# A change to a kernel

A Trainium2 kernel in Tile. Each change is traced through the code before it is run; then its result is given, and at the end why.

## The inputs

From the reference program:

~~~python
D_MODEL = 1024
BATCH = 1
SEQ = 1024
DEPTH = 2
GRID_W = 64
CTX_LEN = 256
N_EVEN = (DEPTH + 1) // 2
N_ODD = DEPTH // 2
NORM_EPS = 1e-6
CONV_WIDTH = D_MODEL // 2
CONV_TAPS = 3
RWKV_HEAD = 64
RWKV_HEADS = (D_MODEL // 2) // RWKV_HEAD
RWKV_WIDTH = RWKV_HEADS * RWKV_HEAD
DECAY_LORA = 64
ICLR_LORA = 64
RWKV_GN_EPS = 64e-5
A_COLS = 4 * CONV_WIDTH
RWKV_SHIFT_COLS = 3 * RWKV_WIDTH + DECAY_LORA + ICLR_LORA
RWKV_SPLITS = (RWKV_WIDTH, 2 * RWKV_WIDTH, 3 * RWKV_WIDTH, 3 * RWKV_WIDTH + DECAY_LORA)
EV_PROJ = A_COLS + RWKV_SHIFT_COLS + RWKV_WIDTH
EV_MIX = CONV_WIDTH + RWKV_WIDTH
MLA_HEADS = 8
QK_NOPE = 128
QK_ROPE = 64
V_HEAD = 128
Q_LORA = 384
KV_LORA = 256
MLA_WIDTH = MLA_HEADS * V_HEAD
Z_OFF = Q_LORA + KV_LORA + QK_ROPE
OD_PROJ = Z_OFF + MLA_WIDTH
SM_SCALE = (QK_NOPE + QK_ROPE) ** -0.5
ROPE_THETA = 10000.0
ROPE_PAIRS = QK_ROPE // 4
Q_BLOCK = 128
kernel_name = 'hybrid_conv_rwkv7_mla_prefix_dit'
_first_inputs = setup_inputs
~~~

The reference program's inputs, by name, type and shape:

~~~text
x: float32 [1, 1024, 1024]
c: float32 [1, 1024]
ctx: float32 [1, 256, 1024]
c_ctx: float32 [1024]
ada_w: float32 [2, 1024, 3072]
ada_b: float32 [2, 3072]
norm_w: float32 [2, 1024]
ev_w_in: float32 [1, 1024, 4224]
ev_conv_w: float32 [1, 3, 512]
ev_mu: float32 [1, 1664]
ev_k_k: float32 [1, 512]
ev_k_a: float32 [1, 512]
ev_w0: float32 [1, 2, 512]
ev_w2: float32 [1, 2, 64, 512]
ev_a0: float32 [1, 2, 512]
ev_a2: float32 [1, 2, 64, 512]
ev_r_k: float32 [1, 8, 64]
ev_lnx_w: float32 [1, 512]
ev_lnx_b: float32 [1, 512]
ev_w_out: float32 [1, 1024, 1024]
od_w_in: float32 [1, 1024, 1728]
od_q_a_norm: float32 [1, 384]
od_kv_a_norm: float32 [1, 256]
od_w_qb: float32 [1, 384, 1536]
od_w_kvb: float32 [1, 256, 2048]
od_gq_nope: float32 [1, 128]
od_gq_rope: float32 [1, 64]
od_gk_nope: float32 [1, 128]
od_gk_rope: float32 [1, 64]
od_w_o: float32 [1, 1024, 1024]
~~~

## The kernel

This version passes the check below. Parts that the changes do not touch are left out, as marked.

~~~python
import math
from contextlib import ExitStack
import numpy as np
import concourse.bass as bass
import concourse.tile as tile
from concourse import mybir
F32 = mybir.dt.float32
F32R = mybir.dt.float32r
I32 = mybir.dt.int32
AF = mybir.ActivationFunctionType
ALU = mybir.AluOpType
ET = mybir.EngineType
PSUM = bass.MemoryType.PSUM
DRAM = bass.MemoryType.DRAM
P = 128
D = 1024
KT = 8
NCTX = 256
NLAT = 1024
T = NCTX + NLAT
NT = T // P
C = 64
NCH = T // C
NCC = NCTX // C
# ... lines 25 to 41 left out
STEPS = (list(range(NCH)), list(range(NCC - 1, -1, -1)) + list(range(NCH - 1, NCC - 1, -1)))
def build(ctx, tc, I, out, dbg=None):
    nc = tc.nc
    V, S, G, TE, SY = nc.vector, nc.scalar, nc.gpsimd, nc.tensor, nc.sync
    dbg = dbg or {}
    def f(t):
        return t.bitcast(F32)
    def dump(name, t):
        if name in dbg:
            SY.dma_start(out=dbg[name], in_=f(t))
    dram = ctx.enter_context(tc.tile_pool(name="dram", bufs=1, space=DRAM))
    const = ctx.enter_context(tc.tile_pool(name="const", bufs=1))
    rkv_d = [dram.tile([P, 4, T], F32, name=f"rkv_d{j}") for j in range(4)]
    mix_d = [dram.tile([P, 4, T], F32, name=f"mix_d{i}") for i in range(2)]
    zb_d, bon_d = (dram.tile([P, 4, T], F32, name=n) for n in ("zb_d", "bon_d"))
    y_d = dram.tile([5, P, 4, 4, C], F32, name="y_d")
# ... lines 58 to 64 stand in the diff
    bt_d = [dram.tile([2, 2, NCH, 32, 32], F32, name=f"bt_d{j}") for j in range(4)]
    cst = const.tile([P, NCST], F32, name="cst")
    vec = const.tile([P, NVEC], F32, name="vec")
    cT = const.tile([P, KT, 2], F32, name="cT")
    SY.dma_start(out=cT, in_=I["cT"])
    SY.dma_start(out=cst, in_=I["cst"])
    SY.dma_start(out=vec, in_=I["vec"])
    def vc(name, i=0, n=1):
        s = _VEC[name][0] + i
        return vec[:, s:s + n]
    def cc(name):
        s, n = _CST[name]
        return cst[:, s:s + n]
    ident, bones, sel = cc("ident"), cc("bones"), cc("sel")
    mask = cc("mask")
    ones = const.tile([P, P], F32, name="ones")
# ... lines 81 to 84 left out
    S.activation(sc, cT, AF.Tanh, scale=0.5)
    V.tensor_scalar(sc, sc, 0.5, 0.5, op0=ALU.mult, op1=ALU.add)
    V.tensor_tensor(sc, sc, cT, op=ALU.mult)
# ... lines 88 to 103 left out
    def rsqrt_steps(pool, y, v, shape, tag):
        t = pool.tile(shape, F32, tag=tag + "_t", name=tag + "_t") if pool else tag
        V.tensor_scalar(y.bitcast(I32), v.bitcast(I32), 1, None, op0=ALU.logical_shift_right)
# ... lines 107 to 112 left out
    def split(H, L, x, eng=V):
        S.copy(H, x)
        eng.tensor_tensor(L, x, f(H), op=ALU.subtract)
    adas = [const.tile([P, 24, 2], F32, name=f"ada{l}") for l in range(2)]
    gsc = [const.tile([P, KT, 2], F32, name=f"gsc{l}") for l in range(2)]
    def ada(l, part, wpool, pspool, wt, pst, cw, wb=1, dma=SY, ahead=None, ep=None):
# ... lines 119 to 123 left out
        for n in range(0, D, cw):
# ... lines 125 to 127 left out
            for kt in range(KT):
                g = kt % 4
                TE.matmul(ps[32 * g:32 * g + 32, 0:cw], scp[:, kt, :], w[:, kt, :], start=kt < 4, stop=kt >= 4,
                          tile_position=(0, 32 * g))
# ... lines 132 to 136 left out
            for m in range(nm):
                TE.matmul(ps[:, m, :], ev[:, m * P:(m + 1) * P], sel, start=True, stop=True)
            c0 = part * 8 + n // P
            V.tensor_tensor(adas[l][:, c0:c0 + nm, :].rearrange("p m s -> p s m"), ps.rearrange("p m s -> p s m"),
                            vc("adab", l * 24 + c0, nm).unsqueeze(1).broadcast_to([P, 2, nm]), op=ALU.add)
            if part == 1:
                V.scalar_tensor_tensor(gsc[l][:, c0 - 8:c0 - 8 + nm].rearrange("p m s -> p s m"),
                                       adas[l][:, c0:c0 + nm].rearrange("p m s -> p s m"), 1.0,
                                       vc("norm", l * 8 + c0 - 8, nm).unsqueeze(1).broadcast_to([P, 2, nm]),
# ... lines 146 to 153 left out
    def rms_steps(pool, pspool, sq, w, n=D, st=None, b=None, dgs=4):
        nt = w // P
        rows = sq.shape[0]
        if st is None:
            st = pspool.tile([P, 8], F32, tag="rbc", name="rst")
        for i in range(nt):
            TE.matmul(st[:, i:i + 1], sq[:, i * P:(i + 1) * P], ones[0:rows, 0:1], start=True, stop=True)
# ... lines 161 to 165 left out
        V.tensor_tensor(dg, ident.unsqueeze(1).broadcast_to([P, nt, P]), y[:, :nt].unsqueeze(2).broadcast_to([P, nt, P]),
# ... lines 167 to 170 left out
        TE.matmul(b[:, :w], ones, dg.rearrange("p a b -> p (a b)"), start=True, stop=True)
# ... lines 172 to 174 left out
    def squares(pool, acc, x, first, eng):
        sq = pool.tile([P, 2, 256], F32, tag="sq", name="sq")
        S.activation(sq, x, AF.Square)
        if first:
            eng.tensor_tensor(acc, sq[:, 0], sq[:, 1], op=ALU.add)
        else:
            eng.tensor_tensor(sq[:, 0], sq[:, 0], sq[:, 1], op=ALU.add)
            eng.tensor_tensor(acc, acc, sq[:, 0], op=ALU.add)
    def finished(pool, pspool, l, H, L, xs, acc, n0):
# ... lines 184 to 186 left out
        for i, x in enumerate(xs):
            V.tensor_tensor(x, x, bc.unsqueeze(1).broadcast_to([P, 2, 256]), op=ALU.mult)
            for e in range(2):
                kt = 2 * i + e
                g, b = gsc[l][:, kt, s:s + 1], adas[l][:, kt, s:s + 1]
                if e:
                    S.activation(x[:, e], x[:, e], AF.Identity, scale=g, bias=b)
# ... lines 194 to 198 left out
    def weights(pool, src, shape, tag, bufs=1, raw=None, size=None, dma=SY, eng=V):
        n = shape[1] * shape[2]
        w = pool.tile([P, size or n], F32, tag=raw or tag + "r", name=tag + "r", bufs=bufs)
        w = w[:, :n].rearrange("p (a b) -> p a b", a=shape[1])
        dma.dma_start(out=w, in_=src)
        def parts():
            wh = pool.tile(shape, F32R, tag=tag + "h", name=tag + "h")
            wl = pool.tile(shape, F32R, tag=tag + "l", name=tag + "l")
            split(wh, wl, w, eng)
            return wh, wl
        return parts
    def gemm3(ps, WH, WL, XH, XL, n):
        q = 0
        for kt in range(n):
            for w, x in ((WH, XH), (WH, XL), (WL, XH)):
                TE.matmul(ps, w(kt), x(kt), start=q == 0, stop=q == 3 * n - 1)
                q += 1
    hs = (slice(0, 64), slice(64, 128))
    pe = const.tile([P, 2, NCH, 4], F32, name="pe")
    ch0 = ExitStack()
    hp = ch0.enter_context(tc.tile_pool(name="h0", bufs=1, side="left"))
    H = hp.tile([P, KT, T], F32R, name="h0H")
    L = hp.tile([P, KT, T], F32R, name="h0L")
    c0 = ExitStack()
    pp = c0.enter_context(tc.tile_pool(name="pad", bufs=1, side="left"))
    ep = c0.enter_context(tc.tile_pool(name="e0p", bufs=1, side="left"))
    wp = c0.enter_context(tc.tile_pool(name="w0p", bufs=2, side="left"))
    pps = c0.enter_context(tc.tile_pool(name="p0ps", bufs=2, space=PSUM))
    psd = c0.enter_context(tc.tile_pool(name="d0ps", bufs=1, space=PSUM))
    order = [12, 4, 0, 8, 5, 1, 9, 13, 17, 18, 19, 20, 6, 2, 10, 14, 7, 3, 11, 21, 22, 23, 24, 15, 25, 26, 27, 28, 16, 29, 30, 31, 32]
    raw, cur = [], []
    def fetch(dma=S):
        if order:
            raw.append(weights(wp, I["w_in"][order.pop(0)], [P, KT, P], "w", dma=dma))
    def fetched():
        if raw:
            cur.append(raw.pop(0)())
    pads = []
    for i in range(2):
        t = pp.tile([P, T + 3], F32, name=f"pad{i}")
        pads.append(t)
# ... lines 240 to 247 left out
    psb = c0.enter_context(tc.tile_pool(name="prps", bufs=2, space=PSUM))
    psa = c0.enter_context(tc.tile_pool(name="psA", bufs=2, space=PSUM))
    psm = c0.enter_context(tc.tile_pool(name="psM", bufs=1, space=PSUM))
    with ExitStack() as c2:
        x2 = c2.enter_context(tc.tile_pool(name="x0b", bufs=2, side="right"))
        wad = c2.enter_context(tc.tile_pool(name="x0w", bufs=1, side="right"))
        c2.enter_context(tc.manual_schedule(engines={ET.PE, ET.DVE, ET.Pool}))
        xs = []
        for n0 in range(0, T, 256):
            x = x2.tile([P, KT, 256], F32, tag="x", name="x", bufs=5)
            SY.dma_start(out=x, in_=I["xT"][:, :, n0:n0 + 256])
            xs.append([x[:, i:i + 2] for i in range(0, KT, 2)])
# ... lines 260 to 264 left out
        for i in range(4):
            for e in range(2):
                ws[e].append(wad.tile([P, KT, 256], F32, tag="adaw", name="adaw", bufs=4))
# ... lines 268 to 274 left out
        for n, x in enumerate(xs):
            acc = accs[:, 2 * (n % 2):2 * (n % 2) + 2]
            sqs = []
            for i, t in enumerate(x):
                sqs.append(pads[i % 2][:, i // 2 * 512:i // 2 * 512 + 512].rearrange("p (a b) -> p a b", a=2))
# ... lines 280 to 283 left out
            for i in range(2):
                TE.matmul(st[:, 2 * n + i:2 * n + i + 1], acc[:, 0, i * P:(i + 1) * P], ones[:, 0:1], start=True, stop=True)
# ... lines 286 to 290 left out
        for n, t in enumerate(bank3):
            w = 4 if n < 2 else 2
            dg = pads[n % 2][:, n // 2 * 512:n // 2 * 512 + w * P].rearrange("p (a b) -> p a b", b=P)
            V.tensor_tensor(dg, ident.unsqueeze(1).broadcast_to([P, w, P]),
                            y[:, 4 * n:4 * n + w].unsqueeze(2).broadcast_to([P, w, P]), op=ALU.mult)
            TE.matmul(t[:, 0:w * P], ones, dg.rearrange("p a b -> p (a b)"), start=True, stop=True)
# ... lines 297 to 302 left out
        first = [[pps.tile([P, 512], F32, tag="p", name="p"), pps.tile([P, 512], F32, tag="p", name="p"),
# ... lines 304 to 306 left out
        def product(x, i, g):
            (wh, wl), ps, (n0, n1) = firsts[x], first[x][g], GROUPS[g]
            for kt in (2 * i, 2 * i + 1):
                for e, (w, h) in enumerate(((wh, H), (wh, L), (wl, H))):
                    TE.matmul(ps[:, :n1 - n0], w[:, kt, :], h[:, kt, n0:n1], start=kt + e == 0, stop=kt + e == 9)
        for i in range(4):
            rest = []
            for n, x in enumerate(xs):
# ... lines 315 to 317 left out
                for e in range(2):
# ... lines 319 to 321 left out
                    if n in MDA:
                        S.activation(h[:, e], t, AF.Identity, bias=b)
                        rest.append((V.scalar_tensor_tensor, (lo[:, e], t, b, f(h[:, e])), dict(op0=ALU.add, op1=ALU.subtract)))
                    else:
                        S.activation(t, t, AF.Identity, bias=b)
# ... lines 327 to 334 left out
                if i == 0 and n == SPLIT:
                    fetched()
                    firsts.append(cur.pop())
# ... lines 338 to 353 left out
    def pad_pieces(n0, n1):
        r = []
        for a, b, o in ((n0, min(n1, NCTX), 1), (max(n0, NCTX), n1, 2)):
            if a < b:
                r.append((a + o, a - n0, b - a))
        return r
    more = steps(*(ada(l, part, wp, psd, "ar", "d", P, dma=S) for l, part in ((0, 2), (1, 1), (1, 0), (1, 2))))
    def project(m):
        if first:
            if len(first) == 1:
                fetch()
            for ps, (n0, n1) in zip(first.pop(0), GROUPS):
# ... lines 366 to 368 left out
        for x, (n0, n1) in enumerate(GROUPS):
            ps = pps.tile([P, 512], F32, tag="p", name="p")
            for kt in range(KT):
                for e, (w, h) in enumerate(((wh, H), (wh, L), (wl, H))):
                    TE.matmul(ps[:, :n1 - n0], w[:, kt, :], h[:, kt, n0:n1], start=kt + e == 0, stop=kt + e == KT + 1)
# ... lines 374 to 406 left out
                n0, n1, ps = part
                for a, o, w in pad_pieces(n0, n1):
                    V.tensor_tensor(g[:, a - 1:a - 1 + w], ps[:, o:o + w], g[:, a - 1:a - 1 + w], op=ALU.mult)
            yield
        for part in project(20 + j * 4):
            if part:
                n0, n1, ps = part
                z = silu_ps(ps, n1 - n0)
                for a, o, w in pad_pieces(n0, n1):
                    V.scalar_tensor_tensor(z[:, o:o + w], z[:, o:o + w], 0.5, g[:, a - 1:a - 1 + w], op0=ALU.mult, op1=ALU.mult)
                (G if j == 3 else SY).dma_start(out=mix_d[0][:, j, n0:n1], in_=z)
            yield
    def zb(j):
        for part in project(13 + j):
            if part:
# ... lines 422 to 431 stand in the diff
        scanm = cc("scan")
        NB, N = 4, 256
        wl = lp.tile([P, T], F32R, name="wl")
        al = lp.tile([P, T], F32R, name="al")
        w2h, w2l = (lp.tile([P, 2, 2, P], F32R, name=n) for n in ("w2h", "w2l"))
        G.tensor_copy(w2l[64:128].rearrange("p a b c -> p (a b c)"), dv[64:128, 56:57].broadcast_to([64, 4 * P]))
        w2s = []
        Es = [bp.tile([P, NB, C + 1], F32, name=f"E{i}") for i in range(2)]
        for i in range(2):
            G.memset(Es[i][:, :, 0:1], 1.0)
        ready, done, turn = set(), [0] * 4, [0]
        def spare():
            turn[0] += 1
            if turn[0] % 2:
                return psm.tile([P, 512], F32, tag="m", name="m")
            return psd.tile([P, 512], F32, tag="d", name="m")
        LAG = 4
        def shifted(i):
# ... lines 450 to 476 left out
            if e == 1:
# ... lines 478 to 481 left out
                for n0, n1 in GROUPS:
# ... lines 483 to 485 left out
                    TE.matmul(ps[:, :n1 - n0], bones, sq[:, n0:n1], start=True, stop=True)
# ... lines 487 to 491 left out
            if e == 2:
                vt = ep.tile([P, T + 1], F32, tag="eb", name="vt")[:, 0:T].rearrange("p (m i) -> p m i", i=P)
                for m0 in range(0, NT, 4):
                    n = min(4, NT - m0)
                    ps = spare().rearrange("p (a b) -> p a b", b=P)
                    for m in range(n):
                        TE.transpose(ps[:, m, :], o[:, (m0 + m) * P:(m0 + m + 1) * P], ident)
# ... lines 499 to 501 left out
                for b in range(2):
                    for h in range(2):
                        SY.dma_start(out=v_d.rearrange("c p j w -> p c j w")[hs[h], b::2, j, :], in_=vt[hs[b], :, hs[h]])
# ... lines 505 to 512 left out
        cs = ExitStack()
# ... lines 514 to 516 left out
        def load_x(j, q):
            xs.append(bp.tile([P, 4, N], F32, tag="x", name="x", bufs=2))
            SY.dma_start(out=xs[-1], in_=rkv_d[j][:, :, q * N:q * N + N])
        def load_w2(j):
            w = lp.tile([P, 2, P], F32, tag="w2", name="w2")
            for e in range(2):
                SY.dma_start(out=w[hs[e]], in_=I["wa2"][e][:, :, j * P:(j + 1) * P])
            w2s.append(w)
        def split_w2():
            w = w2s.pop()
            for e in range(2):
                for h in range(2):
                    S.copy(w2h[hs[h], e], w[hs[e]])
                V.tensor_tensor(w2l[0:64, e], w[hs[e]], f(w2h[hs[e], e]), op=ALU.subtract)
        def unit(j, q):
            n0, c0 = q * N, q * NB
            bks, BKs, ARs = {}, {}, {}
            def decays(d):
# ... lines 535 to 539 left out
                for e, w in enumerate((wl, al)):
                    TE.matmul(ps[:, e], w2h[:, e, d, :], w[:, n0:n0 + N], start=True, stop=False)
                    TE.matmul(ps[:, e], w2l[:, e, d, :], w[:, n0:n0 + N], start=False, stop=True)
# ... lines 543 to 547 left out
                bk = bp.tile([P, NB, 2, C], F32, tag="bk", name="bk", bufs=2)
                S.activation(bk[:, :, 0], c3(t2), AF.Copy, bias=-0.5, scale=-0.5)
                S.activation(rev(bk[:, :, 1]), c3(t2), AF.Identity, bias=omhka[:, j:j + 1], scale=hka[:, j:j + 1])
                S.activation(E[:, :, 1:C + 1], c3(t1), AF.Exp, scale=-0.5 * KAPPA)
                S.activation(t1, t1, AF.Exp, scale=0.5 * KAPPA)
                S.copy(pe[:, d, c0:c0 + NB, j], E[:, :, C])
                bks[d] = bk, t1
            def operands(d):
# ... lines 556 to 561 left out
                AR = bp.tile([P, NB, 2, C], F32, tag="AR", name="AR", bufs=2)
                V.tensor_tensor(AR[:, :, 0], a, E[:, :, 0:C], op=ALU.mult)
                V.tensor_tensor(AR[:, :, 1], r, rev(E[:, :, 1:C + 1]), op=ALU.mult)
                V.tensor_tensor(bk[:, :, 0], bk[:, :, 0], a, op=ALU.mult)
                V.tensor_tensor(bk[:, :, 1], bk[:, :, 1], c3(x[:, 2]), op=ALU.mult)
                BK = bp.tile([P, NB, 2, C], F32, tag="BK", name="BK", bufs=2)
# ... lines 568 to 570 left out
                else:
                    V.tensor_tensor(BK, bk, c3(t1).unsqueeze(2).broadcast_to([P, NB, 2, C]), op=ALU.mult)
                BKs[d], ARs[d] = BK, AR
                if d:
                    kds = x[:, 2]
                    V.tensor_tensor(c3(kds), bks[0][0][:, :, 1], bks[1][0][:, :, 1], op=ALU.add)
                    V.scalar_tensor_tensor(kds, kds, vc("r_k", j), x[:, 1], op0=ALU.mult, op1=ALU.mult)
            def chunks(d):
                BK, AR = BKs[d], ARs[d]
                M = bp.tile([P, NB, 2, 3, C], F32, tag="M", name="M", bufs=2)
                pa = [psa.tile([P, NB, 2, C], F32, tag="A", name="A") for _ in range(2)]
                for c in range(NB):
                    for h in range(2):
                        TE.matmul(pa[h][:, c], BK[hs[h], c], AR[hs[h], c], start=True, stop=True, tile_position=(64 * h, 0))
                for h in range(2):
                    V.tensor_tensor(M[:, :, h, ::2], pa[h], mask[:, d * P:(d + 1) * P].rearrange("p (x w) -> p x w", x=2)
                                    .unsqueeze(1).broadcast_to([P, NB, 2, C]), op=ALU.mult)
                ps = psb.tile([P, NB, P], F32, tag="b", name="b")
# ... lines 589 to 601 stand in the diff
                TE.matmul(ps[:, :N], bones, x[:, 2], start=True, stop=True)
                V.tensor_tensor(x[:, 3], x[:, 3], ps[:, :N], op=ALU.mult)
                for h in range(2):
                    SY.dma_start(out=bon_d[hs[j % 2], j // 2 * 2 + h, n0:n0 + N], in_=x[hs[h], 3])
            return decays, operands, chunks, bonus
        def merge(j):
            turn[0] += 1
            if j == 3 and turn[0] % 2:
                t = psa.tile([P, 2, 2 * P], F32, tag="A", name="m").rearrange("p a b -> p (a b)")
            elif turn[0] % 2:
                t = psm.tile([P, 512], F32, tag="m", name="m")
            else:
                t = psb.tile([P, 512], F32, tag="b", name="m")
            return t[:, 0:320].rearrange("p (u t) -> p u t", t=32)
        def invert(j):
            eng = G if j < 3 else SY
            BL = vp.tile([4 * NCH, 2, 32, 32], F32, tag="vA", name="BL")
            for d in range(2):
                for h in range(2):
                    for b in range(2):
                        p0, r0 = (2 * d + h) * NCH, b * 32
                        eng.dma_start(out=BL[p0:p0 + NCH, b], in_=g2_d[d][:, h, r0:r0 + 32, j, r0:r0 + 32])
            tm = vp.tile([4 * NCH, 32 * 32], F32, tag="vB", name="tm")
            yield
            for q in range(1, 31):
# ... lines 627 to 629 left out
                V.tensor_tensor(tv, BL[:, :, q:q + 1, q + 1:32].broadcast_to([4 * NCH, 2, q, m]),
                                BL[:, :, 0:q, q:q + 1].broadcast_to([4 * NCH, 2, q, m]), op=ALU.mult)
# ... lines 632 to 635 left out
            BT = vp.tile([4 * NCH, 32, 32], F32, tag="vB", name="BT")
            V.tensor_copy(BT, BL[:, 0].rearrange("p s t -> p t s"))
            eng.dma_start(out=bi_d[j].rearrange("d h u b s t -> (d h u) b s t"), in_=BL)
            eng.dma_start(out=bt_d[j].rearrange("d h u s t -> (d h u) s t"), in_=BT)
# ... lines 640 to 642 left out
            def blocks(d):
                W = vp.tile([P, NCH, C], F32, tag=("vA", "vB")[d], name="W")
                if d and j == 3:
                    X, NQ = (vp2.tile([P, NCH, 32], F32, name=n) for n in ("X", "NQ"))
                else:
                    X, NQ = (vp.tile([P, NCH, 32], F32, tag=t, name=t) for t in ("X", "NQ"))
                for h, (rl, rh) in enumerate(rows):
                    eng.dma_start(out=NQ[rl], in_=g2_d[d][:, h, 0:32, j, 32:64].rearrange("u s t -> s u t"))
                    eng.dma_start(out=X[rl], in_=bt_d[j][d, h].rearrange("u s t -> s u t"))
                    for b, rb in enumerate((rl, rh)):
                        eng.dma_start(out=W[rb, :, b * 32:b * 32 + 32], in_=bi_d[j][d, h, :, b].rearrange("u s t -> s u t"))
                    G.memset(W[rh, :, 0:32], 0.0)
                return W, X, NQ
            ahead = [blocks(d) for d in range(2)] if j == 3 else []
            for d in range(2):
                W, X, NQ = ahead[d] if ahead else blocks(d)
                for _ in range((6, 3)[d] if j < 3 else PAUSE[d]):
                    yield
                for i, us in enumerate(halves):
                    ps = merge(j)
                    for rl, rh in rows:
                        for u in range(10):
                            TE.matmul(ps[rh, u, :], NQ[rl, us.start + u, :], X[rl, us.start + u, :], start=True, stop=True,
                                      tile_position=(rl.start, rh.start))
                    for rl, rh in rows:
                        S.copy(NQ[rh, us], ps[rh])
                    if i or j < 3:
                        yield
                for i, us in enumerate(halves):
                    ps = merge(j)
                    for rl, rh in rows:
                        for u in range(10):
                            TE.matmul(ps[rl, u, :], NQ[rh, us.start + u, :], W[rh, us.start + u, 32:64], start=True, stop=True,
                                      tile_position=(rh.start, rl.start))
                    for rl, rh in rows:
# ... lines 678 to 684 stand in the diff
            for job, tail in jobs:
                for n, _ in enumerate(job):
                    next(after, None)
                    yield
                    if tail and n == tail:
                        break
                yield from after
                if tail:
                    after = job
            yield from after
        def shifts(j):
            return [(shifted(i), 4) for i in (4 + j, j, 8 + j)]
        chain = overlapped([(shifted(12), 2)] + shifts(0) + shifts(1) + [(zb(0), 0), (conv(0), 0)] + shifts(2)
                           + [(zb(1), 0)] + shifts(3)
                           + [(t, 0) for t in (conv(1), zb(2), conv(2), zb(3), conv(3))])
        uo = [(j, q) for j in range(4) for q in range(5)]
        us = [unit(*u) for u in uo] + [None]
        inv = iter(())
        owed = paced = 0.0
        def step(rate):
# ... lines 705 to 708 left out
            for i in range(max(k, m)):
                advance(chain, i < k)
                advance(inv, i < m)
# ... lines 712 to 724 left out
        for n, (j, q) in enumerate(uo):
# ... lines 726 to 748 left out
            if q == 4:
                advance(inv, 99)
                inv = invert(j)
        cm.close()
        cb.close()
        vp2 = c1.enter_context(tc.tile_pool(name="inv2", bufs=1, side="right"))
        cs.enter_context(tc.manual_schedule(engines=INVM))
        owed = 0.0
        for n, _ in enumerate(inv):
# ... lines 758 to 762 left out
    c0.close()
    ch0.close()
    cw = ExitStack()
    wop = cw.enter_context(tc.tile_pool(name="wo", bufs=1, side="left"))
    def normalise(pool, y, eng, fine=False):
# ... lines 768 to 773 left out
        V.scalar_tensor_tensor(y3, m[:, 0].unsqueeze(2).broadcast_to([P, 16, C]), -1.0 / C, y3, op0=ALU.mult, op1=ALU.add)
# ... lines 775 to 780 left out
            if fine and i == 1:
                yield
        eng.tensor_tensor(y3, y3, m[:, 2].unsqueeze(2).broadcast_to([P, 16, C]), op=ALU.mult)
        yield o.rearrange("p (s h t) -> p s h t", s=2, h=2)
    def outputs(pool, q, bufs):
        n = slice(q * 256, q * 256 + 256)
        r = []
        for j in (0, 2):
            for src in (bon_d, zb_d):
                r.append(pool.tile([P, 2, 256], F32, tag="gn", name="gn", bufs=bufs))
                SY.dma_start(out=r[-1], in_=src[:, j:j + 2, n])
        return r
    def gated(pspool, y, j, o, bn, zt):
        ps = pspool.tile([P, 4, 2, C], F32, tag="g", name="g")
        for c in range(4):
# ... lines 796 to 802 stand in the diff
        V.scalar_tensor_tensor(zt, zt, 0.5, o, op0=ALU.mult, op1=ALU.mult)
    LATE = (1, 2, 3, 4)
    mq0 = cw.enter_context(tc.tile_pool(name="mq0", bufs=1, side="left"))
    mixes = {}
    def mix_load(pool, tag, e, q, j, bufs=2):
        w = pool.tile([P, 2, 256], F32, tag=tag, name=tag, bufs=bufs)
        SY.dma_start(out=w, in_=mix_d[e][:, j:j + 2, q * 256:q * 256 + 256])
        return w
    WH = [wop.tile([P, KT, P], F32R, name=f"woH{m}") for m in range(8)]
# ... lines 812 to 832 stand in the diff
        def split_out():
            parts = [(m, e) for m in range(8) for e in (slice(0, 4), slice(4, 8))]
            ws = []
            for i, (m, e) in enumerate(parts):
                for x, y in parts[i + len(ws):i + WRB]:
                    ws.append(gp.tile([P, 4, P], F32, tag="wr", name="wr", bufs=WRB))
                    SY.dma_start(out=ws[-1], in_=I["w_out"][x][:, y])
                if not i:
                    yield
                split(WH[m][:, e], WL[m][:, e], ws.pop(0))
                yield
        def early(q):
            r = outputs(gp, q, 4)
            for o in normalise(gp, ys[q], G, True):
                yield
            for x in range(2):
                yield from gated(psG, ys[q], 2 * x, o[:, x], *r[2 * x:2 * x + 2])
                G.dma_start(out=mix_d[1][:, 2 * x:2 * x + 2, q * 256:q * 256 + 256], in_=r[2 * x + 1])
                if x:
                    yield
        def ahead():
            mixes[0, 0] = [mq0.tile([P, 4, 256], F32R, tag=t, name=t) for t in ("mh", "ml")]
            ws = [mix_load(gp, "gn", 0, 0, j, 4) for j in (0, 2)]
            yield
            for j, w in zip((0, 2), ws):
                split(*(t[:, j:j + 2] for t in mixes[0, 0]), w)
                yield
        heads = [(j, h) for j in range(4) for h in range(2)]
        seen = {}
        side = split_out()
# ... lines 863 to 907 stand in the diff
                ys[q] = ys[0]
            yc = ys[q][:, c % 4]
            if c in seen:
                V.tensor_tensor(yc, yps[d], yc, op=ALU.add)
            else:
                S.copy(yc, yps[d])
            seen[c] = seen.get(c, 0) + 1
            if all(seen.get(4 * q + i) == 2 for i in range(4)):
                if q in LATE:
# ... lines 917 to 924 stand in the diff
                    load(d, n + NBUF - 1)
# ... lines 926 to 941 stand in the diff
    ops = ch1.enter_context(tc.tile_pool(name="wops", bufs=4, space=PSUM))
    gps = ch1.enter_context(tc.tile_pool(name="gnps", bufs=2, space=PSUM))
    H = hp.tile([P, KT, T], F32R, name="h1H")
    L = hp.tile([P, KT, T], F32R, name="h1L")
    early = {}
    EARLY, LAST = ((0, NCTX), (NCTX, 768)), (2, 3)
    def products1(wh, wl, n0, n1, pool=ops, tag="o"):
        ps = pool.tile([P, 512], F32, tag=tag, name="p")
        gemm3(ps[:, :n1 - n0], lambda kt: wh[:, kt, :], lambda kt: wl[:, kt, :],
              lambda kt: H[:, kt, n0:n1], lambda kt: L[:, kt, n0:n1], KT)
        return ps
    OUTM = {ET.PE}
    with ExitStack() as c1:
        mp = c1.enter_context(tc.tile_pool(name="mx", bufs=1, side="left"))
        mq = c1.enter_context(tc.tile_pool(name="mq", bufs=2, side="left"))
        gp = c1.enter_context(tc.tile_pool(name="mr", bufs=2, side="left"))
        aps = c1.enter_context(tc.tile_pool(name="adaps", bufs=2, space=PSUM))
        c1.enter_context(tc.manual_schedule(engines=OUTM))
        def mixed(x):
# ... lines 961 to 966 left out
            if (q, 0) not in mixes:
                put(0, [mix_load(gp, "gn", 0, q, j, GB) for j in (0, 2)])
            if q in LATE:
                y = gp.tile([P, 4, 4, C], F32, tag="gy", name="gy", bufs=1)
                SY.dma_start(out=y, in_=y_d[q])
                r = outputs(gp, q, GB)
# ... lines 973 to 983 left out
            else:
                ws = [mix_load(gp, "gn", 1, q, j, GB) for j in (0, 2)]
            put(1, ws)
            yield
        GB, XB, GE = 3, 6, (V, V)
# ... lines 989 to 991 left out
        after = iter(())
        advance(mixed(0), 99)
        for x, q in enumerate(quarters):
# ... lines 995 to 1000 left out
            for e in range(2):
                MH, ML = mixes[q, e]
                for m in range(8):
                    advance(after, AFTER.count(8 * e + m))
                    advance(nxt, NEXT[x].count(8 * e + m))
                    for kt in range(4):
                        for i, (w, y) in enumerate(((WH, MH), (WH, ML), (WL, MH))):
                            TE.matmul(ps[m // 2][:, m % 2], w[m][:, 4 * e + kt, :], y[:, kt, :],
                                      start=e + m % 2 + kt + i == 0, stop=e + m % 2 + kt + i == 7)
                    if e and m % 2:
                        xr = mp.tile([P, 2, 256], F32, tag="xr", name="xr", bufs=XB)
                        xs.append(xr)
# ... lines 1013 to 1018 left out
                    if x == 4 and e and m in (2, 4, 6):
                        for i in range(2):
                            c = slice(4 * i, 4 * i + 4)
                            w = gp.tile([P, 4, P], F32, tag="gn", name="wr", bufs=GB)
# ... lines 1023 to 1032 left out
    cw.close()
    dump("h1H", H)
    dump("h1L", L)
    if dbg.get("stop") == 2:
        if "x1" in dbg:
            SY.dma_start(out=dbg["x1"], in_=x1_d)
        ch1.close()
# ... lines 1040 to 1046 left out
    krp = ctx.enter_context(ExitStack()).enter_context(tc.tile_pool(name="kr", bufs=1, side="left"))
    kr1 = krp.tile([P, T], F32R, name="kr1")
    kr2 = krp.tile([P, T], F32R, name="kr2")
    clat = ExitStack()
    lat = clat.enter_context(tc.tile_pool(name="lat", bufs=1, side="left"))
# ... lines 1052 to 1057 left out
    with ExitStack() as c1:
        cp = ExitStack()
        p1 = cp.enter_context(tc.tile_pool(name="p1", bufs=1, side="left"))
        p2 = c1.enter_context(tc.tile_pool(name="p1b", bufs=2, side="right"))
        rps = c1.enter_context(tc.tile_pool(name="p1rp", bufs=2, space=PSUM))
        c1.enter_context(tc.manual_schedule(engines={ET.PE}))
# ... lines 1064 to 1072 left out
        def next_weights(n, s):
            for _ in range(n):
                if todo:
                    m = todo.pop(0)
                    loaded.append((m, weights(p2, I["od_in"][m], [P, KT, P], "w1", 2)))
# ... lines 1078 to 1081 left out
        def normalised(raw, acc, n, gains, dH, dL, n0, n1):
# ... lines 1083 to 1086 left out
            V.tensor_tensor(raw[:, 0:n, n0:n1], raw[:, 0:n, n0:n1], bc.unsqueeze(1).broadcast_to([P, n, w]), op=ALU.mult)
# ... lines 1088 to 1139 left out
        SY.dma_start(out=gcs, in_=I["rope"])
        grope = p1.tile([P, 2, 64], F32, name="grope")
        SY.dma_start(out=grope, in_=I["gqr"].broadcast_to([P, 2, 64]))
        for e in range(2):
            G.tensor_tensor(gcs[:, :, e, :], gcs[:, :, e, :], grope[:, e, :].unsqueeze(1).broadcast_to([P, 8, 64]), op=ALU.mult)
        G.tensor_copy(kr2[64:128, :], dv[64:128, 56:57].broadcast_to([64, T]))
        takes = {}
        for x, (m, (n0, n1)) in enumerate(units):
# ... lines 1148 to 1151 left out
            if (m, n0) == (AWT, NCTX):
                cp.close()
                rw = clat.enter_context(tc.tile_pool(name="a_w", bufs=1, side="left"))
# ... lines 1155 to 1168 left out
            if job:
                jobs.insert(0 if m == 5 else len(jobs), job)
    ch1.close()
    co = ExitStack()
    with ExitStack() as c1:
        kp = c1.enter_context(tc.tile_pool(name="a_kv", bufs=2, side="right"))
        qp = c1.enter_context(tc.tile_pool(name="a_q", bufs=5, side="right"))
        sp = c1.enter_context(tc.tile_pool(name="a_s", bufs=2, side="right"))
        cw = ExitStack()
        rp = cw.enter_context(tc.tile_pool(name="a_k", bufs=1, side="left"))
        rq = cw.enter_context(tc.tile_pool(name="a_r", bufs=1, side="left"))
        psS = c1.enter_context(tc.tile_pool(name="a_psS", bufs=1, space=PSUM))
        psT = c1.enter_context(tc.tile_pool(name="a_psT", bufs=2, space=PSUM))
        psO = c1.enter_context(tc.tile_pool(name="a_psO", bufs=1, space=PSUM))
# ... lines 1183 to 1187 left out
        def kprep(h):
# ... lines 1189 to 1209 left out
            for i in range(0, NT, 4):
                x, r = (a[:, i:min(i + 4, NT)] for a in (raw, rr))
                (V if i == 0 else G).tensor_tensor(x, x, r.unsqueeze(2).broadcast_to(list(x.shape)), op=ALU.mult)
            yield
            for i in range(0, NT, 4):
                n = min(4, NT - i)
                ps = psT.tile([P, 512], F32, tag="t", name="pk")
                for q in range(n):
                    TE.transpose(ps[:, q * P:(q + 1) * P], raw[:, i + q, :], ident)
# ... lines 1219 to 1222 left out
        def qprep(g, q0):
# ... lines 1224 to 1242 left out
            for a, w, e in ((256, 64, 2), (0, P, 0)):
                x = raw[:, :, a:a + 2 * w].rearrange("p i (h c) -> p i h c", h=2)
                (V if g == 0 else G).tensor_tensor(x, x, rr[:, :, e:e + 2].unsqueeze(3).broadcast_to([P, 4, 2, w]), op=ALU.mult)
# ... lines 1246 to 1257 left out
            for h in range(2):
                ps = psT.tile([P, 512], F32, tag="t", name="pq")
                for i in range(4):
                    TE.transpose(ps[:, i * P:(i + 1) * P], raw[:, i, h * P:(h + 1) * P], ident)
# ... lines 1262 to 1266 left out
            for i in range(4):
                TE.transpose(ps[:, i * P:(i + 1) * P], raw[:, i, 256:384], ident)
            for h in range(2):
                t = qt[2 * g + h, q0]
                S.copy(t[0:64, 2], ps[hs[h]])
                V.tensor_tensor(t[64:128, 2], ps[hs[h]], f(t[0:64, 2]), op=ALU.subtract)
# ... lines 1273 to 1275 left out
        def scores(h, n, i, b):
# ... lines 1277 to 1281 left out
            for e, (x, y) in enumerate(((q[:, 0, qs], kH), (q[:, 0, qs], kL), (q[:, 1, qs], kH),
                                        (q[:, 2, qs], kr1), (q[:, 2, qs], kr2))):
                TE.matmul(s, x, y[:, n0:n1], start=e == 0, stop=e == 4)
            if b == 1:
                mxs[i] = sp.tile([P, 10], F32, tag="mx", name="mx", bufs=4)
            V.tensor_reduce(mxs[i][:, b:b + 1], s, axis=mybir.AxisListType.X, op=ALU.max)
        def exps(h, n, i):
# ... lines 1289 to 1291 left out
            pt = sp.tile([P, T], F32, tag="p", name="p", bufs=4)
# ... lines 1293 to 1301 left out
        def transposed(h, n, k):
            ps = psT.tile([P, 2, 256], F32, tag="t", name="pT")
            for e in range(2):
                for i in range(2):
                    TE.transpose(ps[:, e, i * P:(i + 1) * P], pts[h, n, i][:, (2 * k + e) * P:(2 * k + e + 1) * P], ident)
            pH = sp.tile([P, 2, 256], F32R, tag="pH", name="pH", bufs=3)
            pL = sp.tile([P, 2, 256], F32R, tag="pL", name="pL", bufs=3)
            split(pH, pL, ps)
            pHL[k] = pH, pL
        def values(h, n, k):
            vH, vL = kv[h][2:4]
            o = po[:, n % 2, :]
            pH, pL = pHL[k]
            for e in range(2):
                for q_, (a, b) in enumerate(((vH, pH), (vH, pL), (vL, pH))):
                    TE.matmul(o, a[:, 2 * k + e, :], b[:, e, :], start=k + e + q_ == 0, stop=k + e + q_ == 7)
            if k == 4:
                oz = zts[h][:, n * 256:(n + 1) * 256]
                V.scalar_tensor_tensor(oz, oz, 0.5, o, op0=ALU.mult, op1=ALU.mult)
                if h < 7:
                    SY.dma_start(out=oz_d[h, :, n * 256:(n + 1) * 256], in_=oz)
                else:
                    c = slice(n * 256, n * 256 + 256)
                    split(OH[7][:, c], OL[7][:, c], oz)
        def load_z(h):
            zts[h] = sp.tile([P, NLAT], F32, tag="zt", name="zt", bufs=1)
# ... lines 1328 to 1332 left out
        c1.enter_context(tc.manual_schedule(engines=ATTM))
# ... lines 1334 to 1352 left out
        for x, (h, n) in enumerate(groups):
# ... lines 1354 to 1357 left out
            if (h, n) == (7, 0):
                cw.close()
                clat.close()
                op = co.enter_context(tc.tile_pool(name="o_p", bufs=2, side="left"))
# ... lines 1362 to 1365 left out
            for step in ORDER:
# ... lines 1367 to 1370 left out
                elif kind == "v":
                    values(h, n, *args)
# ... lines 1373 to 1388 left out
    with ExitStack() as c1:
        o2 = c1.enter_context(tc.tile_pool(name="o_q", bufs=3, side="right"))
        ops = c1.enter_context(tc.tile_pool(name="o_ps", bufs=4, space=PSUM))
# ... lines 1392 to 1404 left out
    co.close()
def _tables():
# ... lines 1407 to 1418 left out
    row = np.repeat(np.arange(NLAT // 64, dtype=f), 64)
    col = np.tile(np.arange(64, dtype=f), NLAT // 64)
    inv = f(10000.0) ** (-np.arange(16, dtype=f) / f(16))
    ang = np.stack([row[:, None] * inv, col[:, None] * inv], 1)
# ... lines 1423 to 1427 left out
def layout(I):
    I = {k: np.asarray(v) for k, v in I.items()}
    def ch(v):
        return v.reshape(-1, P).T
    def halves(v):
        return v.reshape(v.shape[:-1] + (2, 2, 16)).swapaxes(-3, -2).reshape(v.shape)
# ... lines 1434 to 1436 left out
    def rw(v, axis):
        v = np.moveaxis(v, axis, 0)
        v = v.reshape((2, 2, 2, 64) + v.shape[1:]).swapaxes(1, 2).reshape(v.shape)
# ... lines 1440 to 1442 left out
    X = np.concatenate([I["ctx"][0], I["x"][0]], 0)
# ... lines 1444 to 1452 left out
    def blocks(w, cols):
        k = w.shape[0] // P
# ... lines 1455 to 1458 left out
    W = I["ev_w_in"][0]
    W = np.concatenate([W[:, :3712], rw(W[:, 3712:4224], 1)], 1)
    R["w_in"] = blocks(W, order)
    R["wa2"] = np.stack([I["ev_w2"][0].transpose(1, 0, 2), I["ev_a2"][0].transpose(1, 0, 2)])
    W = I["ev_w_out"][0]
    R["w_out"] = blocks(np.concatenate([W[:512], rw(W[512:], 0)], 0), range(0, D, P))
    W = I["od_w_in"][0]
    W = np.concatenate([W[:, :640], pair(W[:, 640:704]), W[:, 704:]], 1)
    R["od_in"] = blocks(W, range(0, 1792, P))
# ... lines 1468 to 1473 left out
def kernel(**inputs):
# ... lines 1475 to 1478 left out
    for name, a in layout(inputs).items():
        arrays[f"in_{name}_dram"] = a
        aps[name] = nc.dram_tensor(f"in_{name}_dram", a.shape, mybir.dt.from_np(a.dtype), kind="ExternalInput").ap()
    out = nc.dram_tensor("out_0_dram", (KT, P, NLAT), F32, kind="ExternalOutput").ap()
    with tile.TileContext(nc) as tc, ExitStack() as ctx:
# ... lines 1484 to 1487 left out
~~~

## The check

Each version is built for the chip and then run in the instruction-level simulator with its race detector on. The run must end, and the outputs must be finite and agree with the reference within bounds. A version can fail by a data race, a semaphore race, a deadlock, NaN or inf, wrong values, a read of memory that it has not written, or a refusal by the build. The simulator fills memory that was never written with NaN and refuses most reads of bytes that still belong to an earlier tile. Tile gives a tile its slot at its first write; tiles of one tag take their slots in the order in which the code first writes them, while other ready work may be reordered; a deadlock over slots is found when the kernel is built. The race detector takes semaphore waits and drains, with what follows from them, as order. Queue order serves between TensorE's matmuls and transposes, except in the row-tile case below; on another engine it does not order a compute instruction's write after an earlier compute instruction's read, whatever the distance. It also counts as data races, when nothing orders them, two engines on one PSUM bank and 32-partition quadrant, reads included; two matmuls from different row tiles of one tiling mode into one bank and quadrant; and two Pool instructions in which different Q7 cores both read or both write the same 16 partitions, the cores being counted from each operand's start partition. A wait on an engine's compute instruction covers its earlier compute instructions. Most reads of SBUF or PSUM bytes last written under another tensor's name are refused, padding included.

## Change 1, to the kernel above

~~~diff
--- before.py
+++ after.py
@@ -58,7 +58,9 @@
     x1_d = dram.tile([8, P, T], F32, name="x1_d")
     z1_d = dram.tile([8, P, NLAT], F32, name="z1_d")
     oz_d = dram.tile([8, P, NLAT], F32, name="oz_d")
-    xk_d = [dram.tile([NCH, P, 4, 8 * C], F32, name=f"xk_d{d}") for d in range(2)]
+    xa_d = [dram.tile([NCH, P, 4, 2 * C], F32, name=f"xa_d{d}") for d in range(2)]
+    xv_d = [dram.tile([NCH, P, 4, 3 * C], F32, name=f"xv_d{d}") for d in range(2)]
+    xb_d = [dram.tile([NCH, P, 11 * C], F32, name=f"xb_d{d}") for d in range(2)]
     g2_d = [dram.tile([NCH, 2, 64, 4, C], F32, name=f"g2_d{d}") for d in range(2)]
     v_d = dram.tile([NCH, P, 4, C], F32, name="v_d")
     bi_d = [dram.tile([2, 2, NCH, 2, 32, 32], F32, name=f"bi_d{j}") for j in range(4)]
@@ -422,10 +424,12 @@
                 n0, n1, ps = part
                 SY.dma_start(out=zb_d[:, j, n0:n1], in_=silu_ps(ps, n1 - n0))
             yield
+    cv = ExitStack()
+    vp = cv.enter_context(tc.tile_pool(name="inv", bufs=1, side="right"))
+    last_w = []
     with ExitStack() as c1:
         cm = c1.enter_context(ExitStack())
         cm.enter_context(tc.manual_schedule(engines={ET.PE}))
-        vp = c1.enter_context(tc.tile_pool(name="inv", bufs=1, side="right"))
         lp = c1.enter_context(tc.tile_pool(name="lora", bufs=1, side="right"))
         cb = c1.enter_context(ExitStack())
         bp = cb.enter_context(tc.tile_pool(name="prep", bufs=1, side="right"))
@@ -589,13 +593,14 @@
                 for c in range(NB):
                     TE.transpose(ps[:, c, :], BK[:, c], ident)
                 S.copy(M[:, :, :, 1], ps.rearrange("p c (h w) -> p c h w", h=2))
-                xk = xk_d[d][c0:c0 + NB].rearrange("c p j w -> p c j w")[:, :, j, :]
-                SY.dma_start(out=xk[:, :, 0:2 * C], in_=AR.rearrange("p c x w -> p c (x w)"))
+                xa, xv, xb = (t[d][c0:c0 + NB].rearrange(r) for t, r in
+                              ((xa_d, "c p j w -> p c j w"), (xv_d, "c p j w -> p c j w"), (xb_d, "c p w -> p c w")))
+                SY.dma_start(out=xa[:, :, j], in_=AR.rearrange("p c x w -> p c (x w)"))
                 for h in range(2):
                     SY.dma_start(out=g2_d[d][c0:c0 + NB, h].rearrange("c p j w -> p c j w")[:, :, j, :], in_=M[0:64, :, h, 0])
                 for h in range(2):
-                    SY.dma_start(out=xk[hs[h], :, 2 * C:5 * C], in_=M[64:128, :, h].rearrange("p c x w -> p c (x w)"))
-                    SY.dma_start(out=xk[hs[h], :, 6 * C:8 * C], in_=M[0:64, :, h, 1:3].rearrange("p c x w -> p c (x w)"))
+                    SY.dma_start(out=xv[hs[h], :, j], in_=M[64:128, :, h].rearrange("p c x w -> p c (x w)"))
+                    SY.dma_start(out=xb[hs[h], :, j * 2 * C:(j + 1) * 2 * C], in_=M[0:64, :, h, 1:3].rearrange("p c x w -> p c (x w)"))
             def bonus():
                 x = xs.pop(0)
                 ps = psb.tile([P, 512], F32, tag="b", name="b")
@@ -678,7 +683,10 @@
                         S.copy(W[rl, us, 32:64], ps[rl])
                     if j < 3:
                         yield
-                eng.dma_start(out=xk_d[d].rearrange("c p j w -> p c j w")[:, :, j, 5 * C:6 * C], in_=W)
+                if j < 3:
+                    eng.dma_start(out=xb_d[d].rearrange("c p w -> p c w")[:, :, (8 + j) * C:(9 + j) * C], in_=W)
+                else:
+                    last_w.append(W)
                 yield
         def overlapped(jobs):
             after = iter(())
@@ -796,7 +804,7 @@
             TE.transpose(ps[:, c].rearrange("p h t -> p (h t)"), y[:, c, j:j + 2].rearrange("p j i -> p (j i)"), ident)
         yield
         for h in range(2):
-            S.activation(o[:, h].rearrange("p (c t) -> p c t", t=C), ps[:, :, h], AF.Identity,
+            S.activation(o[:, h].rearrange("p (c t) -> p c t", t=C), ps[:, :, 1 - h], AF.Identity,
                          scale=vc("lnw", j + h), bias=vc("lnb", j + h))
         G.tensor_tensor(o, o, bn, op=ALU.add)
         yield
@@ -812,21 +820,21 @@
     WL = [wop.tile([P, KT, P], F32R, name=f"woL{m}") for m in range(8)]
     with ExitStack() as c1:
         c1.enter_context(tc.manual_schedule(engines={ET.PE, ET.DVE, ET.Activation}))
-        yp = c1.enter_context(tc.tile_pool(name="rw_y", bufs=1, side="right"))
-        gp = c1.enter_context(tc.tile_pool(name="gn", bufs=1, side="right"))
-        op = c1.enter_context(tc.tile_pool(name="rw_scan0", bufs=1, side="right"))
-        sp = c1.enter_context(tc.tile_pool(name="rw_scan", bufs=1, side="right"))
+        op = c1.enter_context(tc.tile_pool(name="rw_scan0", bufs=1, side="right", reuse_waits="tile"))
+        yp = c1.enter_context(tc.tile_pool(name="rw_y", bufs=1, side="right", reuse_waits="tile"))
+        gp = c1.enter_context(tc.tile_pool(name="gn", bufs=1, side="right", reuse_waits="tile"))
+        sp = c1.enter_context(tc.tile_pool(name="rw_scan", bufs=1, side="right", reuse_waits="tile"))
         psZ = c1.enter_context(tc.tile_pool(name="rw_psZ", bufs=1, space=PSUM))
         psG = c1.enter_context(tc.tile_pool(name="rw_psG", bufs=1, space=PSUM))
         NBUF, WRB = 3, 5
         ys = {q: yp.tile([P, 4, 4, C], F32, name=f"y{q}") for q in (3, 0, 4, 1)}
-        XK, VT = {}, {}
+        XA, XV, XB, VT = {}, {}, {}, {}
         def load(d, n):
             c = STEPS[d][n]
-            XK[d, n] = op.tile([P, 4, 8 * C], F32, tag=f"XK{d}", name=f"XK{d}", bufs=NBUF)
-            SY.dma_start(out=XK[d, n], in_=xk_d[d][c])
-            VT[d, n] = sp.tile([P, 4, C], F32, tag=f"VT{d}", name=f"VT{d}", bufs=NBUF)
-            SY.dma_start(out=VT[d, n], in_=v_d[c])
+            for x, src, shape, tag in ((VT, v_d, [P, 4, C], "VT"), (XV, xv_d[d], [P, 4, 3 * C], "XV"),
+                                       (XA, xa_d[d], [P, 4, 2 * C], "XA"), (XB, xb_d[d], [P, 11 * C], "XB")):
+                x[d, n] = op.tile(shape, F32, tag=f"{tag}{d}", name=f"{tag}{d}", bufs=NBUF)
+                SY.dma_start(out=x[d, n], in_=src[c])
         for n in range(NBUF - 1):
             for d in range(2):
                 load(d, n)
@@ -863,45 +871,49 @@
         state, Z, U = [None, None], [None, None], [None, None]
         zp, sps, yps = ([psZ.tile([P, 4, C], F32, name=f"{t}{d}") for d in range(2)] for t in "zsy")
         up = psZ.tile([P, 2, 4, C], F32, name="u")
-        A_, R_, AK_, K_, ARK_, W_, B_, ARB_ = range(8)
-        def products(out, d, n, x, y, first=False, last=False):
-            w = XK[d, n]
-            for j, h in heads:
-                TE.matmul(out[hs[h], j], w[hs[h], j, x * C:(x + 1) * C], y[hs[h], j], start=first and j == 0, stop=last and j == 3,
-                          tile_position=(64 * h, 64 * h))
+        def products(*sets):
+            for j in range(4):
+                for out, block, y, other, first, last in sets:
+                    for h in range(2):
+                        r, c = hs[h], hs[h ^ other]
+                        TE.matmul(out[c, j], block(j)[r], y[r, j], start=first and j == 0, stop=last and j == 3,
+                                  tile_position=(r.start, c.start))
+        def block(t, i):
+            return lambda j: t[:, j, i * C:(i + 1) * C]
         def values(d, n):
-            products(zp[d], d, n, AK_, VT[d, n], True, n == 0)
-            if n + 1 < NCH:
-                products(sps[d], d, n, K_, VT[d, n], True)
+            v, w = VT[d, n], XV[d, n]
+            products((zp[d], block(w, 0), v, 0, True, n == 0), (yps[d], block(w, 2), v, 1, True, False))
         def z_part(d, n):
             if n:
-                products(zp[d], d, n, A_, state[d], False, True)
+                w = XA[d, n]
+                products((zp[d], block(w, 0), state[d], 0, False, True), (yps[d], block(w, 1), state[d], 1, False, False))
             Z[d] = sp.tile([P, 4, C], F32, tag=f"Z{d}", name=f"Z{d}", bufs=2)
             S.copy(Z[d], zp[d])
         def u_part(d, n):
-            products(up[:, d], d, n, W_, Z[d], True, True)
+            w, c = XB[d, n], STEPS[d][n]
+            inv = lambda j: w[:, (8 + j) * C:(9 + j) * C] if j < 3 else last_w[d][:, c]
+            products((up[:, d], inv, Z[d], 0, True, True))
+            if n + 1 < NCH:
+                products((sps[d], block(XV[d, n], 1), VT[d, n], 0, True, False))
             U[d] = sp.tile([P, 4, C], F32, tag=f"U{d}", name=f"U{d}", bufs=2)
             S.copy(U[d], up[:, d])
-        def y_part(d, n):
-            products(yps[d], d, n, ARK_, VT[d, n], True)
-            if n:
-                products(yps[d], d, n, R_, state[d])
         def s_part(d, n):
-            if n + 1 == NCH:
-                return
-            products(sps[d], d, n, B_, U[d], False, True)
-            new = sp.tile([P, 4, C], F32, tag=f"S{d}", name=f"S{d}", bufs=2)
-            pb = pe[:, d, STEPS[d][n]].unsqueeze(2).broadcast_to([P, 4, C])
-            if n:
-                t = sp.tile([P, 4, C], F32, tag=f"t{d}", name=f"t{d}")
-                V.tensor_tensor(t, sps[d], state[d], op=ALU.add)
-                V.tensor_tensor(new, t, pb, op=ALU.mult)
-            else:
-                V.tensor_tensor(new, sps[d], pb, op=ALU.mult)
-            state[d] = new
-        def y_end(d, n):
             nonlocal side
-            products(yps[d], d, n, ARB_, U[d], False, True)
+            w = XB[d, n][:, 0:8 * C].rearrange("p (j w) -> p j w", j=4)
+            sets = [(yps[d], block(w, 1), U[d], 1, False, True)]
+            if n + 1 < NCH:
+                sets.insert(0, (sps[d], block(w, 0), U[d], 0, False, True))
+            products(*sets)
+            if n + 1 < NCH:
+                new = sp.tile([P, 4, C], F32, tag=f"S{d}", name=f"S{d}", bufs=2)
+                pb = pe[:, d, STEPS[d][n]].unsqueeze(2).broadcast_to([P, 4, C])
+                if n:
+                    t = sp.tile([P, 4, C], F32, tag=f"t{d}", name=f"t{d}")
+                    V.tensor_tensor(t, sps[d], state[d], op=ALU.add)
+                    V.tensor_tensor(new, t, pb, op=ALU.mult)
+                else:
+                    V.tensor_tensor(new, sps[d], pb, op=ALU.mult)
+                state[d] = new
             c = STEPS[d][n]
             q = c // 4
             if q not in ys:
@@ -917,8 +929,7 @@
                     G.dma_start(out=y_d[q], in_=ys[q])
                 else:
                     side = steps(early(q), side, ahead())
-        for d in range(2):
-            values(d, 0)
+        values(0, 0)
         for n in range(NCH):
             for d in range(2):
                 if n + NBUF <= NCH:
@@ -926,16 +937,15 @@
                 e, m = 1 - d, n - 1 + d
                 z_part(d, n)
                 if m >= 0:
-                    y_end(e, m)
-                    if m + 1 < NCH:
-                        values(e, m + 1)
-                u_part(d, n)
-                y_part(d, n)
+                    s_part(e, m)
                 if d or n != 1:
                     advance(side, 1)
-                s_part(d, n)
-        y_end(1, NCH - 1)
+                u_part(d, n)
+                if m + 1 < NCH:
+                    values(e, m + 1)
+        s_part(1, NCH - 1)
         advance(side, 99)
+    cv.close()
     cs.close()
     ch1 = ExitStack()
     hp = ch1.enter_context(tc.tile_pool(name="h1", bufs=1, side="right"))
~~~

### Trace

1. The diff, hunk by hunk.
- DRAM: `xk_d` is split into `xa_d` (2C), `xv_d` (3C) and `xb_d` (11C).
- Pool `vp` ("inv") moves to `cv` and lives through the scan; `last_w` is new.
- `chunks`: the stores of `AR` and `M` go to the three new tensors.
- `invert`: `W` goes to `xb_d` for j < 3 and stays in SBUF for j = 3.
- `gated`: reads `ps[:, :, 1 - h]` for `o[:, h]`.
- Scan pools are reordered and get `reuse_waits="tile"`; `load` makes four tiles per (d, n).
- `products` takes sets, and `yps` gets `other=1`; `y_part` and `y_end` are merged into the other parts.
- The scan loop is reordered; `cv.close()` comes before `cs.close()`.

2. Do the DRAM layouts match? Old blocks: A, R (0, 1); AK, K, ARK (2 to 4); W (5); B, ARB (6, 7).
- `xa`: block 0 is A, block 1 is R, as `z_part` reads them.
- `xv` comes from `M[64:128, :, h]`: AK, K, ARK. `values` reads 0 into `zp` and 2 into `yps`; `u_part` reads 1 into `sps`.
- `xb`: columns j·128 to (j+1)·128 hold B and ARB, filling 0 to 512. W for j = 0, 1, 2 fills 512 to 704 = 11·64.
Every byte of `xb_d[d][c]` has a writer, so `load` reads nothing unwritten.

3. `last_w`. For j = 3, `ahead` builds W for d = 0 (tag vA) and d = 1 (tag vB), appended in d order. `last_w[d][:, c]` is [P, 64] at chunk c, the index the old store used. No later tile of tags vA or vB is printed, and `cv.close()` follows the last `u_part`. X and NQ for d = 1 live in `vp2`, but only W is kept, and W comes from `vp`. The kept operand stays valid.

4. Space. `vp` holds vA 8192 B, vB 5120 B, X and NQ 2560 B each: 18432 B stay resident. The loads per (d, slot) were 8192 + 1024 = 9216 B. They are now 1024 + 3072 + 2048 + 2816 = 8960 B, which saves 1536 B over six slots. Growth is about 17 KiB. The scan also holds WH and WL (64 KiB), `ys` (16 KiB) and loads (52.5 KiB), with `H` and `L` closed by `ch0.close()`. The full total needs omitted lines. PSUM tiles are unchanged: six, plus `u`, plus `g`, 8 banks.

5. Loop by hand.
- Start: `values(0,0)`.
- n=0, d=0 (m=-1): z(0,0), u(0,0), values(1,0).
- n=0, d=1 (m=0): z(1,0), s(0,0), u(1,0), values(0,1).
- n=1, d=0 (m=0): z(0,1), s(1,0), u(0,1), values(1,1).
- n=19, d=0 (m=18): z(0,19), s(1,18), u(0,19), values(1,19).
- n=19, d=1 (m=19): z(1,19), s(0,19), u(1,19), no values; then s(1,19).
Each (d, n) runs values, z, u, s in that order. `state[d]` is set by s(d,n-1) before z(d,n), and the R product now sits in z with the same state. `yps[d]` is read in s(d,n) before values(d,n+1) restarts it.

6. Load slots. `load(1,n+2)` is traced at (n,1) and takes the slot of (1,n-1), whose last reader s(1,n-1) was traced at (n,0). `load(0,n+2)` at (n,0) replaces (0,n-1), last read at (n-1,1). No load waits on a later instruction, so no slot cycle forms.

7. Written-bits. The Trainium skill, "PSUM — Partial Sum Buffer", states that a start clears the bits of the whole bank on the quadrants written. Start is set at j = 0 for both h, which covers both partition halves of each tile. `up[:, 0]` and `up[:, 1]` share a bank, but each group opens and closes within one `u_part`. `sps[d]` opens in u and closes in s with no other start in its bank. The sums are correct.

8. The swap. With `other=1`, `c = hs[h ^ 1]`, so head h of `yps` lands in the opposite partition half. In `gated`, the transpose moves partitions into `ps[:, c]` viewed as `(h t)`, so the partition half becomes the h axis. Reading `1 - h` restores it. `normalise` reduces along the free axis per partition, which the swap does not affect in the printed lines. The DRAM round trip through `y_d` keeps the layout. Values agree.

9. Do row tiles meet in one bank and quadrant? Before the change, every product used (0,0) or (64,64), so a row tile always had its own partitions. Now `yps[d]` gets row 0 into partitions 64 to 127 and row 64 into partitions 0 to 63. All three `yps` sets carry `other=1`, so within `yps` the mapping is constant. `zp`, `sps` and `up` keep `other=0`. Each is its own tile and bank. For each of these banks, one quadrant sees only one row tile.

10. The other writer in the scan is `gated`, into psG's own bank, with full 128-row transposes. It does not share a bank with the 64-row products. In `u_part`, ScalarE reads `up[:, d]` while the next `u_part` writes `up[:, 1-d]` in the same bank and quadrants. Both are accesses to the single tile `up`, inside which same-bank pairs of two engines are serialised by Tile. The `sps[d]` products traced before `S.copy(U[d], ...)` use another bank. No conflict follows.

11. Manual order on PE, DVE and ScalarE. In s(e,m), PE needs `U[e]`, copied one half-step earlier. PE in u(d,n) needs `Z[d]`, copied in z(d,n), which precedes s(e,m) on ScalarE. The copy `S.copy(yc, yps[d])` waits on PE work traced before it. Every wait points backwards in trace order. The DVE add into `yc` follows the earlier copy under Tile's tracking.

12. Pool lifetimes. `vp` on the right side opens before `lp`, `bp` and `vp2`, and closes after the scan pools, so the stack order holds. `cs` is a schedule context opened at omitted lines. `cv.close()` inside it releases a pool only. The meaning of `reuse_waits="tile"` is not in the printed code. The new scan tiles take bytes of released pools, `lora`, `prep` and `inv2` among them, and each is written before it is read: loads by DMA, `ys[q]` by `S.copy` on first sight, Z and U by their copies, S by `V.tensor_tensor`.

13. Weighing. Layouts, indices, accumulation flags, the head swap and the row-tile mapping all close on printed lines. The riskiest new access is the crossed write `out[c, j]` into `yps[d]`. It is closed by all three `yps` sets passing `other=1` and by `ps[:, :, 1 - h]` in `gated`. Open points are the 17 KiB of growth and the option `reuse_waits="tile"`, which could bring a refusal or a race on reused bytes. Neither is shown by the printed lines. The forecast is a pass.

Verdict before the run: it passes the check (chance of passing: 70 in 100).

### Result

The version passed the check. It also gave the right result on a Trainium2 chip.

## Why change 1 passed

A near version failed with a data race:

~~~text
PsumBankConflict: PSUM bank conflict (core 0): PE WRITE(s0_7676) and the earlier PE WRITE(s0_7676) both use PSUM bank 2, partitions 0-31, and nothing orders them: the earlier instruction is PE instruction #4140 and engine PE is only synchronized with PE instructions through #4139. PSUM collision: two Tensor Engine matmuls from different row tiles (stationary operands at SBUF partitions 0 and 64, tiling mode 64x64) write the same PSUM bank quadrant (partitions 0-63 and 0-63) without ordering. The PE array runs different row tiles of one tiling mode concurrently; on trn2 this is NRT error 1004 (PSUM_COLLISION) at 4 or more fp32 columns per matmul and silently wrong sums at 1-2 columns.
[cut]
~~~

From that version to this one (the hunks that bear on the fault; 2 others are left out):

~~~diff
--- before.py
+++ after.py
@@ -874,7 +874,7 @@
         def products(*sets):
             for j in range(4):
-                for out, block, y, ri, ci, first, last in sets:
+                for out, block, y, other, first, last in sets:
                     for h in range(2):
-                        r, c = hs[h ^ ri], hs[h ^ ci]
+                        r, c = hs[h], hs[h ^ other]
                         TE.matmul(out[c, j], block(j)[r], y[r, j], start=first and j == 0, stop=last and j == 3,
                                   tile_position=(r.start, c.start))
@@ -893,8 +893,7 @@
             w, c = XB[d, n], STEPS[d][n]
             inv = lambda j: w[:, (8 + j) * C:(9 + j) * C] if j < 3 else last_w[d][:, c]
-            sets = [(up[:, d], inv, Z[d], 0, 1, True, True)]
+            products((up[:, d], inv, Z[d], 0, True, True))
             if n + 1 < NCH:
-                sets.append((sps[d], block(XV[d, n], 1), VT[d, n], 0, 0, True, False))
-            products(*sets)
+                products((sps[d], block(XV[d, n], 1), VT[d, n], 0, True, False))
             U[d] = sp.tile([P, 4, C], F32, tag=f"U{d}", name=f"U{d}", bufs=2)
             S.copy(U[d], up[:, d])
@@ -902,7 +901,7 @@
             nonlocal side
             w = XB[d, n][:, 0:8 * C].rearrange("p (j w) -> p j w", j=4)
-            sets = [(yps[d], block(w, 1), U[d], 1, 1, False, True)]
+            sets = [(yps[d], block(w, 1), U[d], 1, False, True)]
             if n + 1 < NCH:
-                sets.insert(0, (sps[d], block(w, 0), U[d], 1, 0, False, True))
+                sets.insert(0, (sps[d], block(w, 0), U[d], 0, False, True))
             products(*sets)
             if n + 1 < NCH:
~~~

The place most open to failure is the new `products(*sets)`, which issues 64x64 matmuls of several sets back to back. The rule, in the message and in the Trainium skill, "PSUM — Partial Sum Buffer", is that matmuls from different row tiles of one tiling mode must not write one bank and quadrant unordered. The line `r, c = hs[h], hs[h ^ other]` keeps it, since every set into one PSUM tile passes the same `other`: 0 for `zp`, `up` and `sps`, 1 for `yps`. Each half of a bank then sees one row tile.

The near version chose row and column apart, `hs[h ^ ri], hs[h ^ ci]`. In `u_part`, `sps[d]` took `0, 0`, row 0 into partitions 0-63. In `s_part` it took `1, 0`, row 64 into partitions 0-63. `yps[d]` took `1, 1` in `s_part`; its sets in `values` and `z_part` are not among the printed hunks. The message matches: stationary operands "at SBUF partitions 0 and 64" writing "partitions 0-63 and 0-63". It also names the tile: `s0_7676` carries the name `s0`, which the code gives to `sps[0]`, the third tile of its pool, in line with "bank 2". Message and skill page agree on error 1004; no chip run of the near version is shown.

The trace in hindsight. Step 9 decided it: "one quadrant sees only one row tile", the property that the near version broke. No step that decides the result is false, but step 12 errs in a detail: `cs = ExitStack()` and `cs.enter_context(tc.manual_schedule(engines=INVM))` are printed, not at omitted lines. The column counts of step 2, the byte counts of step 4 and the loop order of step 5 recount correctly. Step 3 rested on left-out lines for later tiles of tags vA and vB, step 8 on the left-out part of `normalise`, step 12 on the unprinted meaning of `reuse_waits="tile"`. The pass settles both doubts of step 13: the build found space for the growth, and the race detector reported nothing on reused bytes. The correct result on the chip comes from its own run.

To carry over. When a change alters the `tile_position` of tiled matmuls that write a shared PSUM tile, list for every call site the row tile and the output partitions. Within one tiling mode, each bank and quadrant must get one row tile across all calls, unless a wait or an explicit drain lies between them.
